# A change to a kernel

A Trainium2 kernel in Tile. Each change is traced through the code before it is run; then its result is given, and at the end why.

## The inputs

From the reference program:

~~~python
D_MODEL = 1024
BATCH = 1
SEQ = 1024
DEPTH = 1
CHUNK = 128
GM_GROUPS = 8
GM_WIDTH = 512
GM_GROUP_DIM = GM_WIDTH // GM_GROUPS
N_HEADS = 8
N_KV_HEADS = 2
HEAD_DIM = 64
Q_PER_KV = N_HEADS // N_KV_HEADS
Q_WIDTH = N_HEADS * HEAD_DIM
KV_WIDTH = N_KV_HEADS * HEAD_DIM
WINDOW = 128
BLOCK = 128
N_BRANCH = 2
D_FF = ((-(-8 * D_MODEL // 3) + 255) // 256) * 256
IN_WIDTH = 2 * GM_WIDTH + Q_WIDTH + 2 * KV_WIDTH + N_BRANCH * D_MODEL
N_MOD = 6
EPS = 1e-6
NEG_INF = -1e30
kernel_name = "hybrid_gmlp_swa_alibi_adaln_encoder"
_drawn_inputs = setup_inputs
def setup_inputs(seed: int = 0) -> dict:
    key = jax.random.key(seed)
    ks = jax.random.split(key, 20)
    f32 = jnp.float32
    def nrm(k, shape, scale):
        return jax.random.normal(k, shape, f32) * scale
    def gain(k, shape):
        return 1.0 + 0.02 * jax.random.normal(k, shape, f32)
    L, D = DEPTH, D_MODEL
    return {
        "x": nrm(ks[0], (BATCH, SEQ, D), 1.0),
        "c": nrm(ks[1], (BATCH, D), 1.0),
        "w_ada": nrm(ks[2], (L, D, N_MOD * D), 0.5 * D ** -0.5),
        "b_ada": nrm(ks[3], (L, N_MOD * D), 0.02),
        "norm1_g": gain(ks[4], (L, D)),
        "w_in": nrm(ks[5], (L, D, IN_WIDTH), D ** -0.5),
        "gm_v_g": gain(ks[6], (L, GM_WIDTH)),
        "gm_w_s": nrm(ks[7], (L, GM_GROUPS, CHUNK, CHUNK), CHUNK ** -0.5),
        "gm_b_s": gain(ks[8], (L, GM_GROUPS, CHUNK)),
        "q_norm_g": gain(ks[9], (L, HEAD_DIM)),
        "k_norm_g": gain(ks[10], (L, HEAD_DIM)),
        "attn_sink": nrm(ks[11], (L, N_HEADS), 0.5),
        "w_a": nrm(ks[12], (L, GM_WIDTH, D), GM_WIDTH ** -0.5),
        "w_b": nrm(ks[13], (L, Q_WIDTH, D), Q_WIDTH ** -0.5),
        "w_o": nrm(ks[14], (L, D, D), D ** -0.5),
        "norm2_g": gain(ks[15], (L, D)),
        "w_ffn_in": nrm(ks[16], (L, D, 2 * D_FF), D ** -0.5),
        "w_ffn_out": nrm(ks[17], (L, D_FF, D), D_FF ** -0.5),
    }
def setup_inputs(seed=0):
    import zlib
    import numpy as np
    out = dict(_drawn_inputs(seed))
    spreads = {}
    factors = {'b_ada': 2.792,
     'norm1_g': 8.0,
     'gm_v_g': 8.0,
     'gm_b_s': 8.0,
     'q_norm_g': 8.0,
     'k_norm_g': 8.0,
     'attn_sink': 8.0,
     'norm2_g': 8.0}
    for name, (base, spread) in spreads.items():
        noise = np.random.default_rng([zlib.crc32(name.encode()), seed]).standard_normal(out[name].shape)
        drawn = base * np.exp(spread * noise) if base else spread * noise
        out[name] = __import__('jax').numpy.asarray(drawn.astype(out[name].dtype))
    for name, factor in factors.items():
        out[name] = (out[name] * factor).astype(out[name].dtype)
    return out
~~~

## The kernel

This version passes the check below. Parts that the changes do not touch are left out, as marked.

~~~python
from contextlib import ExitStack
import concourse.bass as bass
import concourse.tile as tile
from concourse import mybir
from concourse.masks import make_identity
from concourse._compat import with_exitstack
F32 = mybir.dt.float32
F32R = mybir.dt.float32r
BF16 = mybir.dt.bfloat16
AF = mybir.ActivationFunctionType
ALU = mybir.AluOpType
AX = mybir.AxisListType
PSUM = bass.MemoryType.PSUM
P = 128
D = 1024
S = 1024
KT = D // P
HALF = 512
# ... lines 19 to 56 left out
):
# ... lines 58 to 70 left out
    V, A, G, T = (Engine(e) for e in (nc.vector, nc.scalar, nc.gpsimd, nc.tensor))
    pool = lambda name, bufs=1, **kw: tc.tile_pool(name=name, bufs=bufs, **kw)
    const = ctx.enter_context(pool("const"))
    wpool = ctx.enter_context(pool("wpool", 3))
    hpool = ctx.enter_context(pool("hpool", 4))
    mid = ctx.enter_context(pool("mid", 8))
    t2 = ctx.enter_context(pool("t2", 4))
# ... lines 78 to 88 left out
    def at_bank():
        return psum.tile([P, 512], F32, tag="at", name=nm("at"))
    def tmp(dt=F32):
        return t2.tile([P, 512], dt, tag="t2", name=nm("t2"))
    def stream(tag):
        return t2.tile([P, 512], F32, tag=tag, name=nm(tag), bufs=2)
# ... lines 95 to 113 left out
    def after(ins, prev):
        if prev is not None:
# ... lines 116 to 124 left out
    def unit(src, eng=None, raw=None):
        r = raw if raw is not None else raw_unit(src)
        h = wpool.tile([P, UNIT], F32R, tag="wh", name=nm("wh"))
        l = wpool.tile([P, UNIT], F32R, tag="wl", name=nm("wl"))
        A.copy(h, r)
        (eng or V).tensor_tensor(l, r, h.bitcast(F32), op=ALU.subtract)
        return h, l
    def mm3(out, a, b, first, last):
        T.matmul(out, a[0], b[0], start=first, stop=False)
        T.matmul(out, a[0], b[1], start=False, stop=False)
        T.matmul(out, a[1], b[0], start=False, stop=last)
    ident = const.tile([P, P], F32, tag="ident", name="ident")
    make_identity(nc, ident)
    identr = const.tile([P, P], F32R, tag="identr", name="identr")
    V.tensor_copy(identr, ident)
    ones = const.tile([P, P], F32, tag="ones", name="ones")
    V.memset(ones, 1.0)
    zeros = const.tile([P, P], F32R, tag="zeros", name="zeros")
    V.tensor_scalar(zeros, ones, 0.0, None, op0=ALU.mult)
    nhalf = const.tile([P, 16], F32, tag="nhalf", name="nhalf")
    V.memset(nhalf, -0.5)
    epsc = const.tile([P, 1], F32, tag="epsc", name="epsc")
    V.memset(epsc, EPS)
    cc = const.tile([P, 72], F32, tag="cc", name="cc")
    bada, g1c, g2c, bsT = cc[:, :48], cc[:, 48:56], cc[:, 56:64], cc[:, 64:72]
    badap = const.tile([P, 48], F32, tag="badap", name="badap")
# ... lines 151 to 155 left out
    def silu_rows(crow):
        pcs = [at_bank() for _ in range(2)]
# ... lines 158 to 163 left out
    mod = const.tile([P, 48], F32, tag="mod", name="mod")
    acc_mod = const.tile([P, 48], F32, tag="acc_mod", name="acc_mod")
    SH1, SC1, GT1, SH2, SC2, GT2 = (8 * i for i in range(6))
# ... lines 167 to 171 left out
    def ada_end(col, gain=None):
        o = mod[:, col : col + 1]
        if gain is None:
# ... lines 175 to 191 left out
    x0d, x1sd, pd = rows_d(KT, "x0d"), rows_d(KT, "x1sd"), rows_d(KT, "pd", 2048)
# ... lines 193 to 208 left out
    def bias_base():
        d0, d1 = tmp()[:, :384], tmp()[:, :384]
# ... lines 211 to 213 left out
        V.tensor_tensor(d0, d0, d1, op=ALU.max)
        V.tensor_scalar(d1, d0, float(P), NEG, op0=ALU.is_gt, op1=ALU.mult)
# ... lines 216 to 223 left out
    def open_bank(bank, one, zero):
        T.matmul(bank, zero, one.unsqueeze(1).to_broadcast([P, 4, P]), start=True, stop=False)
# ... lines 226 to 229 left out
    def col_rstd(ss, n, r):
        pt = at_bank()
# ... lines 232 to 234 left out
    def spread(r, n):
        bc = at_bank()
# ... lines 237 to 242 left out
    rcol = [const.tile([P, 5], F32, tag=f"rcol{i}", name=f"rcol{i}") for i in range(4)]
    def sumsq(src, first, ss):
        if first:
            A.activation(ss, src, AF.Square)
        else:
            q = tmp()
            A.activation(q, src, AF.Square)
            V.tensor_tensor(ss, ss, q, op=ALU.add)
    def modulate(src, rb, k, sc, sh, hH, hL, dst):
        shift = mod[:, sh + k : sh + k + 1]
        V.scalar_tensor_tensor(out=dst, in0=src, scalar=mod[:, sc + k : sc + k + 1], in1=rb,
                               op0=ALU.mult, op1=ALU.mult)
        A.activation(hH, dst, AF.Identity, bias=shift)
        V.scalar_tensor_tensor(out=hL, in0=dst, scalar=shift, in1=hH.bitcast(F32),
                               op0=ALU.add, op1=ALU.subtract)
    def split(src, dh, dl, eng=None):
        A.copy(dh, src)
        (eng or V).tensor_tensor(dl, src, dh.bitcast(F32), op=ALU.subtract)
    def kv_norms(banks, n):
        ms = sm(10, "kms")
        i = 0
        for bk, w in banks:
            m = w // 256
            kk = tmp()[:, : 2 * P].rearrange("p (t c) -> p t c", c=P)
# ... lines 267 to 289 left out
    def k_transpose(i, kds):
        n = len(kds)
        pt = at_bank()
# ... lines 293 to 297 left out
        cols = slice(i * P, (i + n) * P)
        A.copy(kbuf[:, 0, :, cols], src)
        V.tensor_tensor(kbuf[:, 1, :, cols], src, kbuf[:, 0, :, cols].bitcast(F32), op=ALU.subtract)
    def q_norm(q):
        qq = tmp()
        A.activation(qq, q, AF.Square)
        ms = sm(NH, "qms")
        V.tensor_reduce(out=ms, in_=qq.rearrange("p (h d) -> p h d", d=HD), axis=AX.X, op=ALU.add)
# ... lines 306 to 311 left out
        V.tensor_tensor(q3, q3, r.unsqueeze(2).to_broadcast([P, NH, HD]), op=ALU.mult)
# ... lines 313 to 322 left out
    def q_transpose(qhls, qdst):
        for g, qhl in enumerate(qhls):
            pt = at_bank()
# ... lines 326 to 328 left out
            A.copy(qdst[:, g * 4 : g * 4 + 4, :], pt.rearrange("p (h t) -> p h t", t=P))
# ... lines 330 to 334 left out
    def scores(b, koff, kv, qs):
        lo, nsb, c0 = window(b, koff)
        n = nsb * P
        kc = slice(lo * P, lo * P + n)
        nmx = sm(QPK, "nmx")
        lbs = []
        for j in range(QPK):
            h = kv * QPK + j
            ps = at_bank()
            T.matmul(ps[:, :n], qs[:, h, :], kbuf[:, 0, kv, kc], start=True, stop=False)
            T.matmul(ps[:, :n], qs[:, h, :], kbuf[:, 1, kv, kc], start=False, stop=True)
            lb = attp.tile([P, 384], F32, tag="lb", name=nm("lb"), bufs=8)[:, :n]
            V.tensor_tensor_reduce(
                out=lb, in0=ps[:, :n], in1=bias[:, h, c0 : c0 + n], op0=ALU.add,
                op1=ALU.min, scale=-1.0, scalar=nsink[:, h : h + 1], accum_out=nmx[:, j : j + 1],
# ... lines 350 to 352 left out
    def exps(lbs, nmx, es, kv):
        V.tensor_tensor(es, sinkb[:, kv * QPK : (kv + 1) * QPK], nmx, op=ALU.add)
        den = sm(QPK, "den")
        for j in range(QPK):
            act[0] = after(A.activation(lbs[j], lbs[j], AF.Exp, bias=nmx[:, j : j + 1], scale=-1.0,
# ... lines 358 to 361 left out
        V.tensor_tensor(den, den, es, op=ALU.add)
# ... lines 363 to 365 left out
    def transposed(lbs):
        pts = []
        for c in range(0, lbs[0].shape[-1], P):
            pt = at_bank()
# ... lines 370 to 376 left out
    def values(b, koff, kv, pts, vts, i, oH, oL):
        lo = window(b, koff)[0]
        po = at_bank()
# ... lines 380 to 384 left out
        rows = slice(kv * HD, (kv + 1) * HD)
        rest = slice((1 - kv) * HD, (2 - kv) * HD)
        o = stream("xs")[rows, :]
        A.copy(o, po[rest, :])
        V.tensor_tensor(o, po[rows, :], o, op=ALU.add)
        cols = slice(i * P, (i + 1) * P)
        split(o.rearrange("p (j t) -> p j t", t=P), oH[rows, :, cols], oL[rows, :, cols], G)
    EARLY = 6
    Q = HALF
    firsts, raw2 = {}, []
    def first_unit(i):
        r = raw_unit(w_gate[EARLY - 2 + i])
        h, l = (firsts[p][:, i * UNIT : (i + 1) * UNIT] for p in range(2))
        A.copy(h, r)
        V.tensor_tensor(l, r, h.bitcast(F32), op=ALU.subtract)
# ... lines 400 to 414 left out
    def ada_load():
        if ada_queue:
            col, gain = ada_queue.pop(0)
            ada_ahead.append((col, gain, raw_unit(w_ada2[col - GT1])))
    def ada_next(more=True):
        if not ada_ahead:
            return
        col, gain, r = ada_ahead.pop(0)
# ... lines 423 to 427 left out
    def ada_half_load(tag="hs"):
        if ada_queue:
            col, gain = ada_queue.pop(0)
            t = [stream(tag) for _ in range(2)]
            for i in range(2):
                load(t[i], w_ada2[col - GT1][:, i * 512 : (i + 1) * 512])
            ada_halves.append((col, gain, t))
    def ada_pair_load():
        i = ada_queue[0][0] - GT1
        t = midt(F32, 2)
        store(t, w_ada2[i : i + 2].rearrange("a p b -> p a b"))
        for j in range(2):
            col, gain = ada_queue.pop(0)
            ada_ahead.append((col, gain, t[:, j, :]))
    def ada_half(more=None):
        if not ada_halves:
            return
        col, gain, t = ada_halves.pop(0)
        part = sm(16, "part")[:, :1]
        for i, acc_col in enumerate((acc_mod[:, col : col + 1], part)):
            V.scalar_tensor_tensor(out=t[i], in0=t[i], scalar=1.0,
                                   in1=silu_c[:, i * 512 : (i + 1) * 512], op0=ALU.mult,
                                   op1=ALU.mult, accum_out=acc_col)
        added(acc_mod[:, col : col + 1], part)
        ada_end(col, gain)
        if more:
            ada_half_load(more)
    def x_rows(hf, k):
        return xT[k * P : (k + 1) * P, hf * HALF : (hf + 1) * HALF]
    def flat(t):
        return t.rearrange("p a b -> p (a b)")
    def added(dst, src):
        V.tensor_tensor(dst, dst, src, op=ALU.add)
    next_x = {}
    def x_square(i):
        if i == 0:
            next_x["ms"] = sm(8, "xms")
        t, c = i // 2, i % 2
        xk = stream("hs")
        load(xk, xr[t * P : (t + 1) * P, c * 512 : (c + 1) * 512])
        A.activation(xk, xk, AF.Square, accum_out=next_x["ms"][:, i : i + 1])
    def x_rstd():
        m = next_x["ms"].rearrange("p (t c) -> p t c", c=2)
# ... lines 471 to 478 stand in the diff
        if k < 4:
            chunk[name] = stream("hs" if name[0] == "a" else "xs")
            store(chunk[name], (x0d if name[0] == "a" else x1sd)[4 * int(name[1]) + k])
    def block_part(name, k, src, kind, bias=None):
        if k == 0:
            blk[name] = (kind(), kind())
        h, l = (x[:, k, :] for x in blk[name])
        if bias is None:
            A.copy(h, src)
            return lambda: V.tensor_tensor(l, src, h.bitcast(F32), op=ALU.subtract)
        A.activation(h, src, AF.Identity, bias=bias)
        return lambda: V.scalar_tensor_tensor(out=l, in0=src, scalar=bias, in1=h.bitcast(F32),
                                              op0=ALU.add, op1=ALU.subtract)
    def block_sums(k, part, kinds):
        c = slice(k, k + 1)
        a0, a1, b0, b1 = (chunk[x] for x in ("a0", "a1", "b0", "b1"))
# ... lines 495 to 524 stand in the diff
        gunits[d] = [unit(None, V, raws[d][0])]
    def gate_sums(d):
        r, b = raws[d]
        s1 = tmp()
        V.tensor_tensor(s1, b[:, :Q], b[:, Q:], op=ALU.add)
        added(b[:, :Q], r[:, :Q])
        added(r[:, :Q], s1)
        added(r[:, Q:], r[:, :Q])
        raws[d] = r, b, s1
    def begin_split(src, n=UNIT):
        h, l = (wpool.tile([P, UNIT], F32R, tag=x, name=nm(x)) for x in ("wh", "wl"))
        A.copy(h, src)
        return (h, l), lambda: V.tensor_tensor(l, src, h.bitcast(F32), op=ALU.subtract)
    def gate_prep_b(d):
        w, low = begin_split(raws[d][1])
        h, l, s1 = tmp(F32R), tmp(F32R), raws[d][2]
        A.copy(h, s1)
        gunits[d] += [w, None, (h, l)]
        return low, lambda: V.tensor_tensor(l, s1, h.bitcast(F32), op=ALU.subtract)
# ... lines 544 to 550 stand in the diff
        first = i in (0, 1, 3)
        if first:
            acc[d, b] = at_bank() if b == 2 else mm_bank()
        w, t, bank = gunits[d][u], blk[name], acc[d, b]
        for k in range(4):
            ks = slice(part * Q + k * P, part * Q + (k + 1) * P)
            for j, (p, q) in enumerate(((0, 0), (0, 1), (1, 0))):
                T.matmul(bank, w[p][:, ks], t[q][:, k, :], start=first and k + j == 0,
                         stop=k == 3 and j == 2, skip_group_check=True)
    gate_t, base_t, branch_t = {}, {}, {}
    def gate_evict(d, i):
        bank, g, c = acc[d, GSTEP[i][3]], gate_t.get(d), base_t.get(d)
        if i == 0:
            base_t[d] = stream("xs")
            A.copy(base_t[d], bank)
            gate_t[d] = midt(F32, 4)
        elif i == 2:
# ... lines 568 to 574 stand in the diff
        branch_t[d] = midt(F32, 4)
        store(flat(branch_t[d]), pd[d])
    def gating(d, hf=None, out=None):
        g, b = gate_t[d], branch_t[d]
        cs = slice(0, 4) if hf is None else slice(2 * hf, 2 * hf + 2)
        V.scalar_tensor_tensor(out=g[:, cs, :], in0=g[:, cs, :], scalar=1.0, in1=b[:, cs, :],
                               op0=ALU.add, op1=ALU.mult)
        for h in range(2) if hf is None else (hf,):
            o = g[:, 2 * h, :] if out is None or h else out
            V.tensor_tensor(o, g[:, 2 * h, :], g[:, 2 * h + 1, :], op=ALU.add)
            if out is None or h:
                store(md[h][d], o)
    def half(hf):
        base = hf * NT
        koff = 0 if hf == 0 else NT - 1
        if hf == 0:
            in_order[0] = True
            xt = [midt(F32, 1) for _ in range(3)]
            xt = [xt[k // 3][:, 0, k % 3 * 640 : (k % 3 + 1) * 640] for k in range(KT)]
            hl4 = midt(F32R, 16)
            base_bias = bias_base()
            build_bias(*base_bias, range(7))
            A.activation(sm(QPK, "es"), ones[:, :QPK], AF.Silu)
            crow = load_cond()
            for k in range(KT):
                load(xt[k], xT[k * P : (k + 1) * P, :640])
            r = ada_pair(0)
            wq0, wk0 = raw_unit(w_q[0]), raw_unit(w_kv[0])
            cond = silu_rows(crow)
            ss = ss_tile()
            sqs = [midt(F32, 1)[:, 0, :] for _ in range(3)]
            for k in range(KT):
                sq = sqs[k // 3][:, k % 3 * 640 : (k % 3 + 1) * 640]
                A.activation(sq, xt[k], AF.Square)
                if k:
                    V.tensor_tensor(ss, prev if k == 1 else ss, sq, op=ALU.add)
                prev = sq
                if k == 1:
                    silu_cond(cond)
                    V.tensor_scalar(badap, bada, 1.0, None, op0=ALU.add)
                    build_bias(*base_bias, range(7, NH))
            total = at_bank()
# ... lines 617 to 620 left out
            A.activation(root, total[:, : NT + 1], AF.Sqrt, scale=1.0 / D, bias=epsc)
            ada_dot(r[:, 0, :], SC1)
            ada_end(SC1, g1c[:, 0:1])
            ada_dot(r[:, 1, :], SH1)
            V.reciprocal(rcol[0], root)
            wq = unit(None, V, wq0)
            wk = [wpool.tile([P, UNIT], F32R, tag=x, name=nm(x)) for x in ("wh", "wl")]
            A.copy(wk[0], wk0)
# ... lines 629 to 631 left out
            A.copy(rb[:, :HALF], spread(rcol[0], NT))
            A.copy(rb[:, HALF:], spread(rcol[0][:, NT : NT + 1], 1))
# ... lines 634 to 639 left out
        kbk = [at_bank() for _ in range(3)]
# ... lines 641 to 646 left out
        for k in range(KT):
            if hf == 0:
                x = xt[k]
                h4 = hl4[:, k, :]
                sh = mod[:, SH1 + k : SH1 + k + 1]
                if 0 < k < KT - 1:
                    r = ada_pair(k + 1)
                V.scalar_tensor_tensor(out=x, in0=x, scalar=mod[:, SC1 + k : SC1 + k + 1], in1=rb,
                                       op0=ALU.mult, op1=ALU.mult)
                ada_end(SH1 + k)
                A.activation(hH[k // 4][:, k % 4, :], x[:, :HALF], AF.Identity, bias=sh)
                if k == 0:
                    V.tensor_tensor(wk[1], wk0, wk[0].bitcast(F32), op=ALU.subtract)
                A.activation(h4, x[:, HALF:], AF.Identity, bias=sh)
                A.activation(x[:, HALF:], x[:, HALF:], AF.Identity, bias=sh)
                G.tensor_tensor(hl4[:, KT + k, :], x[:, HALF:], h4.bitcast(F32), op=ALU.subtract)
                if 0 < k < KT - 1:
                    ada_dot(r[:, 0, :], SC1 + k + 1)
                V.scalar_tensor_tensor(out=hL[k // 4][:, k % 4, :], in0=x[:, :HALF], scalar=sh,
                                       in1=hH[k // 4][:, k % 4, :].bitcast(F32),
                                       op0=ALU.add, op1=ALU.subtract)
                if k < KT - 1:
                    ada_end(SC1 + k + 1, g1c[:, k + 1 : k + 2])
                    ada_dot(r[:, 1, :], SH1 + k + 1)
# ... lines 671 to 674 left out
            else:
                if k == 0:
                    wq, wk = early.pop(0), early.pop(0)
# ... lines 678 to 699 left out
            if hf == 1 and k in (2, 3):
                ada_half_load(("hs", "xs")[k % 2])
            elif hf == 1 and k > 3:
                ada_half(("hs", "xs")[k % 2] if k < 6 else None)
# ... lines 704 to 716 left out
        for t in range(NT):
            (V.tensor_copy if t % 2 else A.copy)(qraw[:, t, :], qps[t])
        kraw, banks = [], []
        for b in range(3):
            w = 512 if hf == 0 and b < 2 else 256
            r = attp.tile([P, 512], F32, tag="pt", name=nm("kraw"), bufs=6)
            (V.tensor_copy if b % 2 else A.copy)(r[:, :w], kbk[b][:, :w])
            banks.append((r, w))
            kraw += [r[:, i : i + 256] for i in range(0, w, 256)]
        def v_product(k):
            wv = wvs[k // 2]
            o = (k % 2) * 512
            for t in range(NT):
                cols = slice(t * P, (t + 1) * P)
                mm3(vps[t], (hH[k // 4][:, k % 4, cols], hL[k // 4][:, k % 4, cols]),
# ... lines 732 to 738 left out
        def prepare(eng=G):
            if srcs:
                units.append(unit(srcs.pop(0), eng))
        def begin_unit():
            r = raw_unit(srcs.pop(0))
            h, l = (wpool.tile([P, UNIT], F32R, tag=x, name=nm(x)) for x in ("wh", "wl"))
            A.copy(h, r)
            units.append((h, l))
            return lambda: V.tensor_tensor(l, r, h.bitcast(F32), op=ALU.subtract)
# ... lines 748 to 751 left out
        def gate_part(wg, pg, ks):
            for k in ks:
                kc = slice(k * P, (k + 1) * P)
                mm3(pg, (wg[0][:, kc], wg[1][:, kc]),
# ... lines 756 to 760 left out
        def u_filler(k, ts):
# ... lines 762 to 765 left out
            for t in ts:
                cols = slice(t * P, (t + 1) * P)
                mm3(ups[t], (hH[k // 4][:, k % 4, cols], hL[k // 4][:, k % 4, cols]),
                     (wu[0][:, o : o + 512], wu[1][:, o : o + 512]), k == 0, k == KT - 1)
            if k == KT - 1:
                for t in ts:
                    (V.tensor_copy if t % 2 else A.copy)(ut[:, t, :], ups[t])
# ... lines 773 to 782 left out
        def fill(n):
            for _ in range(n):
                if fillers:
                    f = fillers.pop(0)
                    f[0](*f[1:])
        if hf == 0:
            def x_spread():
                bc = spread(rcol[1], NT)
                next_x["rb"] = ss_tile()[:, :HALF]
                A.copy(next_x["rb"], bc)
            xks = {}
            def x_load(k):
                xks[k] = stream(("hs", "xs")[k % 2])
                load(xks[k], xT[k * P : (k + 1) * P, HALF:])
            def x_mod(k):
# ... lines 798 to 802 left out
                if k < KT:
                    xk = xks[k]
                    V.scalar_tensor_tensor(out=xk, in0=xk, scalar=mod[:, SC1 + k : SC1 + k + 1],
                                           in1=next_x["rb"], op0=ALU.mult, op1=ALU.mult)
                    store(x1sd[k], xk)
                    A.activation(h_next[0][k // 4][:, k % 4, :], xk, AF.Identity,
                                 bias=mod[:, SH1 + k : SH1 + k + 1])
                if k:
                    x_low(k - 1)
            def x_low(k):
                hi, lo = (t[k // 4][:, k % 4, :] for t in h_next)
                V.scalar_tensor_tensor(out=lo, in0=xks.pop(k),
                                       scalar=mod[:, SH1 + k : SH1 + k + 1],
                                       in1=hi.bitcast(F32), op0=ALU.add, op1=ALU.subtract)
# ... lines 817 to 872 left out
        vgs = [tmp() for _ in range(NT)]
# ... lines 874 to 877 left out
        for s in range(nw):
# ... lines 879 to 892 left out
            if s == nw - 1:
                for vg in vgs:
                    act[0] = after(A.activation(vg, vg, AF.Gelu_apprx_tanh), act[0])
                for t, vg in enumerate(vgs[:3]):
                    V.tensor_tensor_reduce(
                        out=stream("hs"), in0=vg, in1=vg, op0=ALU.mult, op1=ALU.add,
                        scale=1.0, scalar=0.0, accum_out=vr[:, t : t + 1])
# ... lines 900 to 902 left out
            if s == nw - 1:
                A.activation(stream("hs"), vgs[3], AF.Square, accum_out=vr[:, 3:])
# ... lines 905 to 914 left out
        for t, vg in enumerate(vgs):
            cs = slice(t * HD, (t + 1) * HD)
            v3 = vg.rearrange("p (g d) -> p g d", d=HD)
            A.activation(vH[:, :, cs], v3, AF.Identity, scale=vr[:, t : t + 1])
            V.scalar_tensor_tensor(
                out=vL[:, :, cs], in0=v3, scalar=vr[:, t : t + 1], in1=vH[:, :, cs].bitcast(F32),
                op0=ALU.mult, op1=ALU.subtract)
# ... lines 922 to 928 left out
        ws = units[8]
        for gp in range(GROUPS // 2):
            pg = at_bank()
            for e in range(2):
                g = 2 * gp + e
                wc = slice(g * P, (g + 1) * P)
                mm3(pg[:, e * 256 : (e + 1) * 256], (ws[0][:, wc], ws[1][:, wc]),
                    (vH[:, g, :], vL[:, g, :]), True, True)
            for e in range(2):
                g = 2 * gp + e
                uu = ut[:, :, g * HD : (g + 1) * HD]
                V.scalar_tensor_tensor(
                    out=uu, in0=pg[:, e * 256 : (e + 1) * 256].rearrange("p (n d) -> p n d", d=HD),
                    scalar=bsT[:, g : g + 1], in1=uu, op0=ALU.add, op1=ALU.mult,
                )
        def gate_act(pg):
            sg = tmp()
            A.activation(sg, pg, AF.Tanh, scale=0.5)
            return sg
        sgs = [gate_act(pg) for pg in gates0]
        prepare()
        for ct in range(4):
            pt = at_bank()
            for t in range(NT):
                T.transpose(pt[:, t * P : (t + 1) * P], ut[:, t, ct * P : (ct + 1) * P], ident)
            split(pt, gH[:, ct, :], gL[:, ct, :])
        gates = sgs
        wab = units[9:11]
        abr = [raw_unit(w_ab[2 + i]) for i in range(1 + hf)]
        early_raw = []
        jobs = []
        if hf == 0:
            ada_load()
            x_spread()
            x_load(0)
            x_load(1)
            jobs.extend((k, lambda k=k: x_mod(k)) for k in range(KT))
            jobs.append((7, lambda: x_mod(KT)))
        else:
            apool_ctx.close()
# ... lines 969 to 975 stand in the diff
        for d in range(KT):
            in_order[0] = d < 2
            if 0 < d < KT - 1:
                wab.append(unit(None, V, abr.pop(0)))
                if d + 2 + hf < KT:
                    abr.append(raw_unit(w_ab[d + 2 + hf]))
            elif d:
                if hf == 0:
                    early.append(unit(None, V, early_raw[0]))
                else:
                    gate_sums(2)
                    for low in gate_prep_b(2):
                        low()
            if hf and d == 5:
                gate_load(2)
            if hf and d == 6:
# ... lines 992 to 997 stand in the diff
                    mm3(pb, (wab[d][0][:, kc], wab[d][1][:, kc]), (t[0][:, k, :], t[1][:, k, :]),
                        k == 0, k == 3)
                if d < 2:
                    sg = gates.pop(0)
                    V.scalar_tensor_tensor(out=sg, in0=sg, scalar=1.0, in1=pb, op0=ALU.add,
                                           op1=ALU.mult)
                    ms.append(sg)
                else:
                    c = tmp()
                    A.copy(c, pb)
                    j = 2 * hf + br
                    nc.scalar.dma_start(pd[d][:, j * Q : (j + 1) * Q], c)
            if d < 2:
                V.tensor_tensor(ms[0], ms[0], ms[1], op=ALU.add)
                store(md[hf][d], ms[0])
            in_order[0] = False
            while jobs and jobs[0][0] <= d:
                jobs.pop(0)[1]()
            if hf == 0:
                ada_next(d < 4)
                if d > 5:
                    early_raw.append(raw_unit((w_q[0], w_kv[0])[d - 6]))
        if hf == 0:
# ... lines 1021 to 1026 stand in the diff
    m_src = {}
    def m_load(m, hf, k, t=None):
        m_src[k] = t = stream("hs") if t is None else t
        store(t, md[hf][k])
# ... lines 1031 to 1048 stand in the diff
        gate_step(d, 1)
        gate_evict(d, 1)
        gate_step(d, 2)
        gate_evict(d, 2)
        if d > 2:
            if last:
                m0.extend(m_tiles(midt))
                for k in range(2):
                    m_load(m0, 0, k)
                m_src[6] = tmp()
                gating(d - 1, None, m_src[6])
            else:
                gating(d - 1)
        if not last:
            branch_load(d + 1)
            ada_half("hs")
        gate_step(d, 3)
        gate_evict(d, 3)
        if not last:
            gate_prep_a(d + 1)
        else:
            wo_next = unit(w_o[0], V)
            for k in (0, 1):
                m_split(m0, k)
                m_load(m0, 0, k + 2)
        gate_step(d, 4)
        gate_evict(d, 4)
        if not last:
            gate_sums(d + 1)
            low_b, low_s = gate_prep_b(d + 1)
        else:
            m_split(m0, 6)
            for k in (2, 3):
                m_split(m0, k)
                m_load(m0, 0, k + 2)
            m_src[7] = tmp()
            gating(d, 0, m_src[7])
        gate_step(d, 5)
# ... lines 1087 to 1093 stand in the diff
    in_order[0] = False
    for k in (4, 5, 7):
        m_split(m0, k)
    gate_step(KT - 1, 6)
    gate_evict(KT - 1, 6)
    gating(KT - 1, 1)
    m = m0
    for hf in range(2):
        if hf == 1:
            h2[0] = [[hid(), hid()], [hid(), hid()]]
            x1B.extend([midt(F32, 4), midt(F32, 4)])
            h2m.extend([midt(F32, 4), midt(F32, 4)])
            for part in range(2):
                firsts[part] = flat(jt(F32R, 4))
        ss = ss_tile()[:, :HALF]
        def mod2(d):
            xk = stream("hs")
            load(xk, x1d[d * P : (d + 1) * P, :HALF])
            hi, lo = (t[d // 4][:, d % 4, :] for t in h2[0])
            modulate(xk, rb, d, SC2, SH2, hi, lo, h2m[d // 4][:, d % 4, :])
        for d in range(KT):
            wo = wo_next
            if d < KT - 1:
                wo_next = unit(w_o[d + 1])
            elif hf == 0:
                wo_next = unit(w_o[0])
            else:
                raw1 = raw_unit(w_gate[1])
                raw2.append(raw_unit(w_gate[2]))
            if hf == 1 and d == 6:
                early.append(unit(w_gate[0], V))
            in_order[0] = hf == 1 and d > 5
            if hf == 1 and d in (2, 4):
                early.append(first_unit(d // 2 - 1))
            xk = stream("xs")
            load(xk, x_rows(hf, d))
            pw = mm_bank()
            for k in range(KT):
                if hf == 1 and (d, k) == (1, 4):
                    col_rstd(sums[0], NT, rcol[2])
                if hf == 1 and (d, k) == (2, 6):
                    rb = spread(rcol[2], NT)
                kc = slice(k * P, (k + 1) * P)
                mm3(pw, (wo[0][:, kc], wo[1][:, kc]),
                    (m[k // 4][0][:, k % 4, :], m[k // 4][1][:, k % 4, :]), k == 0, k == KT - 1)
            if hf == 1:
                if d < 2:
                    ada_half(None if d else "hs")
                for i in {2: (0,), 3: (1, 2), 4: (3,), 5: (4,), 6: (5,), 7: (6,)}.get(d, ()):
                    mod2(i)
            x1 = tmp() if hf == 0 else x1B[d // 4][:, d % 4, :]
            V.scalar_tensor_tensor(out=x1, in0=pw, scalar=mod[:, GT1 + d : GT1 + d + 1], in1=xk,
# ... lines 1146 to 1174 left out
    B11, B21 = ((h2[0][0][q], h2[0][1][q]) for q in range(2))
    T1, T2 = ((fpt(f"{n}h"), fpt(f"{n}l")) for n in ("tt1", "tt2"))
    def split_low(src, h, l):
        V.tensor_tensor(l, src, h.bitcast(F32), op=ALU.subtract)
    def split2(src, h, l):
        A.copy(h, src)
# ... lines 1181 to 1186 left out
        h = wpool.tile([P, UNIT], F32R, tag="wh", name=nm("wh"))
# ... lines 1188 to 1203 left out
    def prep(f, u, part):
        g, r = RG[f], RU.get(f)
        if part == 0:
            if u == 1:
                V.tensor_tensor(ws[:, Q:], r[:, :Q], r[:, Q:], op=ALU.add)
                V.scalar_tensor_tensor(out=ws[:, :Q], in0=ws[:, Q:], scalar=-1.0, in1=g[:, :Q],
                                       op0=ALU.mult, op1=ALU.subtract)
            elif u == 2:
                V.tensor_tensor(ws[:, Q:], g[:, :Q], r[:, :Q], op=ALU.add)
                V.tensor_tensor(ws[:, :Q], g[:, Q:], ws[:, :Q], op=ALU.subtract)
            U[f, u] = wtiles(UNIT if u < 3 else Q)
            A.copy(U[f, u][0], (g, ws, ws, r[:, Q:])[u])
            return
        h, l = U[f, u]
        V.tensor_tensor(l, (g, ws, ws, r[:, Q:])[u], h.bitcast(F32), op=ALU.subtract)
# ... lines 1219 to 1222 left out
    STEPS = ((0, 0, "B11", "a", True), (0, 1, "B21", "b", True), (1, 0, "T2", "a", False),
             (1, 1, "T1", "c", True), (2, 1, "T3", "a", False), (2, 0, "B22", "c", False),
             (3, 0, "T4", "a", False))
    BLK = {"B11": B11, "B21": B21, "T1": T1, "T2": T2}
    banks, keep, hidden = {}, {}, {}
    def product(f, i):
        u, part, t, b, first = STEPS[i]
        t = BLK[t]
        if first:
            banks[f, b] = mm_bank() if b == "a" and f % 6 > 1 else at_bank()
        o = banks[f, b]
        w = U[f, u]
        for k in range(4):
            ks = slice(part * Q + k * P, part * Q + (k + 1) * P)
# ... lines 1237 to 1241 left out
    def plain_row(f):
        o = banks[f, "x"] = at_bank()
        w = U[f, 3]
        for part, t in enumerate((B11, B21)):
            for k in range(4):
                ks = slice(part * Q + k * P, part * Q + (k + 1) * P)
                for j, (p, q) in enumerate(((0, 0), (0, 1), (1, 0))):
                    T.matmul(o, w[p][:, ks], t[q][:, k, :], start=part + k + j == 0,
                             stop=part == 1 and k == 3 and j == 2)
    def hidden_tiles(f):
# ... lines 1252 to 1255 left out
        return [o[:, i * Q : (i + 1) * Q] for i in (2 * t, 2 * t + 1)]
    def evict_plain(f):
        V.tensor_tensor(hidden_tiles(f)[0], banks[f, "x"], keep[f, "s"], op=ALU.mult)
    def evict(f, i):
        a, b, c = (banks.get((f, x)) for x in "abc")
        e, t = divmod(f, 2)
        if i == 0:
            keep[f, "s"] = stream("hs") if f in (4, 5) else tmp()
            A.copy(keep[f, "s"], a)
# ... lines 1265 to 1268 left out
        elif i == 2:
            keep[f, "v"] = tmp() if f == 1 else stream("xs")
            A.copy(keep[f, "v"], a)
        elif i == 3:
            keep[f, "c"] = stream("xs")
            A.copy(keep[f, "c"], c)
# ... lines 1275 to 1288 left out
    def run_later(n):
        for _ in range(n):
            if later:
                later.pop(0)()
    def hidden_sums(f):
# ... lines 1294 to 1297 left out
        b = [o[:, i * Q : (i + 1) * Q] for i in range(4)]
        d = [n[:, i * Q : (i + 1) * Q] for i in range(4)]
        if t == 0:
            later.append(lambda: V.tensor_tensor(d[0], b[0], b[1], op=ALU.subtract))
            return
        pool_dma(tA[e], o)
        later.append(lambda: V.scalar_tensor_tensor(out=d[1], in0=d[0], scalar=-1.0, in1=b[3],
                                                    op0=ALU.mult, op1=ALU.subtract))
        later.append(lambda: V.tensor_tensor(d[2], b[3], b[1], op=ALU.subtract))
        later.append(lambda: (V.scalar_tensor_tensor(out=d[3], in0=d[1], scalar=-1.0, in1=b[2],
                                                     op0=ALU.mult, op1=ALU.subtract),
# ... lines 1309 to 1314 left out
    def out_sums(e, part):
        w = wo_raw[e]
        a11, a21, a12, a22 = (w[:, i * Q : (i + 1) * Q] for i in range(4))
        out, a, b = ((a22, a21, a22), (a21, a11, a21), (a11, a22, a11), (a12, a11, a12))[part]
        V.tensor_tensor(out, a, b, op=ALU.add)
        if part == 3:
            pool_dma(wS[e], w)
    X0, X1 = x1B
    SHA = lambda k: mod[:, SH2 + k : SH2 + k + 1]
    chain = []
    def scaled(x, k, col, rb):
        V.scalar_tensor_tensor(out=x[:, k, :], in0=x[:, k, :], scalar=mod[:, SC2 + col : SC2 + col + 1],
                               in1=rb, op0=ALU.mult, op1=ALU.mult)
    def low(src, t, k):
        V.tensor_tensor(t[1][:, k, :], src, t[0][:, k, :].bitcast(F32), op=ALU.subtract)
    def t1_sum(k):
        V.tensor_tensor(X0[:, k, :], h2m[0][:, k, :], X0[:, k, :], op=ALU.subtract)
        A.copy(T1[0][:, k, :], X0[:, k, :])
    def t2_sum(k):
        V.scalar_tensor_tensor(out=X0[:, k, :], in0=X1[:, k, :], scalar=SHA(k + 4),
                               in1=X0[:, k, :], op0=ALU.add, op1=ALU.add)
        A.copy(T2[0][:, k, :], X0[:, k, :])
    def t34_sum(q, k):
        m = h2m[q][:, k, :]
        V.scalar_tensor_tensor(out=m, in0=X0[:, k, :], scalar=SHA(k + 4 * q), in1=m,
                               op0=ALU.subtract, op1=ALU.subtract)
        A.copy(BLK[("T3", "T4")[q]][0][:, k, :], m)
    def b22_low(k):
        t = BLK["B22"]
        V.scalar_tensor_tensor(out=t[1][:, k, :], in0=X1[:, k, :], scalar=SHA(k + 4),
                               in1=t[0][:, k, :].bitcast(F32), op0=ALU.add, op1=ALU.subtract)
    def b22_high(k):
        A.activation(BLK["B22"][0][:, k, :], X1[:, k, :], AF.Identity, bias=SHA(k + 4))
    def chain_12(rb):
        for k in range(4):
# ... lines 1350 to 1352 left out
            if k:
                chain.append(lambda k=k: low(X0[:, k - 1, :], T2, k - 1))
            chain.append(lambda k=k: low(X0[:, k, :], T1, k))
            chain.append(lambda k=k: t2_sum(k))
        chain.append(lambda: low(X0[:, 3, :], T2, 3))
    def chain_rest():
        def new_block(name):
            if name == "B22":
# ... lines 1361 to 1365 left out
        for name, q in (("T3", 0), ("B22", None), ("T4", 1)):
            for k in range(4):
                if q is None:
                    chain.append(lambda k=k: (k or new_block("B22"), b22_low(k)))
                    continue
                chain.append(lambda k=k, q=q, name=name: (k or new_block(name), t34_sum(q, k)))
                if k:
                    chain.append(lambda k=k, q=q, name=name:
                                 low(h2m[q][:, k - 1, :], BLK[name], k - 1))
            if q is not None:
                chain.append(lambda q=q, name=name: low(h2m[q][:, 3, :], BLK[name], 3))
    def run_chain(n):
        for _ in range(n):
            if chain:
                chain.pop(0)()
# ... lines 1381 to 1392 left out
    def out_row(e, t, d):
        return w_out[2 * e + t][:, d * Q : (d + 1) * Q]
    def blk(x, i):
        return lambda e: x[e][:, i * Q : (i + 1) * Q]
    OUT = (
        (lambda e: out_row(e, 0, 0), blk(tA, 0), 1, True),
        (lambda e: out_row(e, 1, 0), blk(tA, 2), 1, False),
        (blk(wS, 1), blk(tB, 2), 0, True),
        (lambda e: out_row(e, 1, 1), blk(tB, 3), 0, False),
        (blk(wS, 3), blk(tB, 0), 1, True),
        (blk(wS, 0), blk(tB, 1), 1, False),
        (blk(wS, 2), blk(tA, 3), 1, False),
    )
    work = [(i, e) for i in range(7) for e in range(NP)]
    raws, ready = {}, {}
    outp = []
    def fetch(n):
        if n < len(work):
# ... lines 1411 to 1415 left out
            raws[n] = r
            dma(r[:, :Q], OUT[i][0](e))
            dma(r[:, Q:], OUT[i][1](e))
    def split_step(n):
        if n < len(work):
# ... lines 1421 to 1425 left out
            split2(raws[n], *ready[n])
    with tc.manual_schedule():
# ... lines 1428 to 1450 left out
        for f in range(1, EARLY):
            for i in range(2):
                if (f, i) == (1, 0):
                    continue
                product(f, i)
                if (f, i) == (3, 1):
                    U[0, 3] = wtiles()
                    A.copy(U[0, 3][0], RU[0])
# ... lines 1459 to 1509 left out
        acc = [[None, None], [None, None]]
        c1, e7, e4 = (midt(F32, 4) for _ in range(3))
        def load_acc(q, hf):
            acc[q][hf] = midt(F32, 4)
            pool_dma(acc[q][hf], x1d[q * HALF : (q + 1) * HALF, hf * HALF : (hf + 1) * HALF]
                .rearrange("(a p) t -> p a t", p=P))
        def put(q, hf, d):
            (dma if (q, hf) == (0, 1) else pool_dma)(
                outT[(4 * q + d) * P : (4 * q + d + 1) * P, hf * HALF : (hf + 1) * HALF],
                acc[q][hf][:, d, :])
        def finish(i, d, bank):
            gt = mod[:, GT2 + d : GT2 + d + 1]
            if i == 0:
                A.copy(c1[:, d, :], bank)
            elif i == 1:
                o = acc[0][0][:, d, :]
                V.scalar_tensor_tensor(out=o, in0=bank, scalar=gt, in1=o, op0=ALU.mult, op1=ALU.add)
                put(0, 0, d)
            elif i == 2:
                V.tensor_tensor(e7[:, d, :], bank, c1[:, d, :], op=ALU.add)
            elif i == 3:
                V.tensor_tensor(e4[:, d, :], bank, c1[:, d, :], op=ALU.add)
            elif i == 4:
                V.tensor_tensor(e4[:, d, :], e4[:, d, :], bank, op=ALU.subtract)
            elif i == 5:
                last5[d] = tmp()
                A.copy(last5[d], bank)
            else:
                o = acc[0][1][:, d, :]
                V.scalar_tensor_tensor(out=o, in0=bank, scalar=gt, in1=o, op0=ALU.mult, op1=ALU.add)
                put(0, 1, d)
        last5 = {}
        def finish_rest(i, d):
            if i == 3:
                o = acc[0][1][:, d, :]
                V.scalar_tensor_tensor(out=o, in0=c1[:, d, :], scalar=mod[:, GT2 + d : GT2 + d + 1],
# ... lines 1546 to 1549 left out
        def second_row(d):
            for hf, x in enumerate((e4, e7)):
                o = acc[1][hf][:, d, :]
# ... lines 1553 to 1556 left out
        V.tensor_scalar(ngt, mod[:, GT2 + 4 : GT2 + 8], -1.0, None, op0=ALU.mult)
        def step_mm(n, d):
# ... lines 1559 to 1561 left out
            ds, ts = slice(d * P, (d + 1) * P), slice(Q, 2 * Q)
# ... lines 1563 to 1566 left out
        for n, (i, e) in enumerate(work):
            _, _, b, first = OUT[i]
            if e == 0 and first:
                sets[b] = [at_bank() if b else mm_bank() for _ in range(4)]
# ... lines 1571 to 1648 left out
~~~

## The check

Each version is built for the chip and then run in the instruction-level simulator with its race detector on. The run must end, and the outputs must be finite and agree with the reference within bounds. A version can fail by a data race, a semaphore race, a deadlock, NaN or inf, wrong values, a read of memory that it has not written, or a refusal by the build. The simulator fills memory that was never written with NaN and refuses most reads of bytes that still belong to an earlier tile. Tile gives a tile its slot at its first write; tiles of one tag take their slots in the order in which the code first writes them, while other ready work may be reordered; a deadlock over slots is found when the kernel is built.

## Change 1, to the kernel above

~~~diff
--- before.py
+++ after.py
@@ -471,8 +471,7 @@
         s = sm(4, "xs4")
         V.tensor_tensor(s, m[:, :, 0], m[:, :, 1], op=ALU.add)
         rstd(s, NT, rcol[1])
-    shd = const.tile([P, 16], F32, tag="shd", name="shd")
-    dsh, nsh = shd[:, :4], shd[:, 4:8]
+    dsh = const.tile([P, 16], F32, tag="dsh", name="dsh")[:, :4]
     blk = {}
     chunk = {}
     def block_load(k, name):
@@ -495,30 +494,33 @@
         if part == 0:
             if k == 0:
                 V.tensor_tensor(dsh, mod[:, SH1 + 4 : SH1 + 8], mod[:, SH1 : SH1 + 4], op=ALU.subtract)
-                V.tensor_scalar(nsh, mod[:, SH1 + 4 : SH1 + 8], -1.0, None, op0=ALU.mult)
-            low = block_part("B21", k, a1, kinds[0], mod[:, SH1 + 4 + k : SH1 + 5 + k])
             V.tensor_tensor(b1, b1, b0, op=ALU.subtract)
-            low()
-            low = block_part("T3", k, b1, kinds[1], dsh[:, c])
-            low1 = block_part("B11", k, a0, kinds[0], mod[:, SH1 + k : SH1 + k + 1])
-            V.tensor_tensor(a1, a0, a1, op=ALU.subtract)
-            added(a1, b1)
-            low()
-            low = block_part("T4", k, a1, kinds[2])
-            low1()
-            low()
-            block_load(k + 1, "a1")
+            low3 = block_part("T3", k, b1, kinds[1], dsh[:, c])
+            V.tensor_tensor(b0, b0, a0, op=ALU.subtract)
+            low1 = block_part("T1", k, b0, kinds[1])
+            low3()
+            added(b1, a0)
+            low2 = block_part("T2", k, b1, kinds[1], mod[:, SH1 + 4 + k : SH1 + 5 + k])
+            if k < 3:
+                low1()
+            low2()
+            if k == 3:
+                low1()
+            block_load(k + 1, "b0")
+            for x in blk["B22"]:
+                A.activation(x[:, k, :], x[:, k, :].bitcast(F32), AF.Copy, scale=-1.0)
             return
-        V.tensor_tensor(b0, a0, b0, op=ALU.subtract)
-        low1 = block_part("T1", k, b0, kinds[1])
-        V.scalar_tensor_tensor(out=a0, in0=b1, scalar=-1.0, in1=a0, op0=ALU.mult, op1=ALU.subtract)
-        low = block_part("N2", k, a0, kinds[1], nsh[:, c])
+        low = block_part("B11", k, a0, kinds[0], mod[:, SH1 + k : SH1 + k + 1])
+        low1 = block_part("B21", k, a1, kinds[0], mod[:, SH1 + 4 + k : SH1 + 5 + k])
+        low()
         low1()
-        block_load(k + 1, "b0")
+        block_load(k + 1, "a0")
+        V.tensor_tensor(a1, b1, a1, op=ALU.subtract)
+        low = block_part("T4", k, a1, kinds[2])
+        block_load(k + 1, "b1")
         low()
-        block_load(k + 1, "b1")
-        block_load(k + 1, "a0")
-    raws, gunits, acc = {}, {}, {}
+        block_load(k + 1, "a1")
+    raws, gunits, acc, held = {}, {}, {}, []
     def gate_load(d):
         raws[d] = raw_unit(w_ga[d]), raw_unit(w_gb[d])
     def gate_prep_a(d):
@@ -544,7 +546,7 @@
     def gate_prep_c(d):
         gunits[d][2], low = begin_split(raws.pop(d)[0])
         return low
-    GSTEP = ((0, 0, "B11", 0), (1, 0, "T3", 1), (0, 1, "B21", 0), (2, 0, "N2", 2),
+    GSTEP = ((0, 0, "B11", 0), (1, 0, "T3", 1), (0, 1, "B21", 0), (2, 0, "T2", 2),
              (1, 1, "T4", 1), (3, 0, "T1", 2), (2, 1, "B22", 2))
     def gate_step(d, i):
         u, part, name, b = GSTEP[i]
@@ -568,7 +570,8 @@
             A.activation(g[:, 0, :], bank, AF.Tanh, scale=0.5)
         else:
             o = g[:, (3, None, 1, 1, 3, 2)[i - 1], :]
-            V.tensor_tensor(o, bank, o if i in (4, 5) else c, op=ALU.add)
+            x, op = (bank, ALU.add) if i in (1, 4) else (o if i == 5 else c, ALU.subtract)
+            V.tensor_tensor(o, x, (o if i == 4 else c) if x is bank else bank, op=op)
             if i > 3:
                 A.activation(o, o, AF.Tanh, scale=0.5 if i == 6 else -0.5)
     def branch_load(d):
@@ -969,7 +972,7 @@
             jpools.append(ffn_ctx.enter_context(pool("j", 6, reuse_waits="tile")))
             kinds = (lambda: midt(F32R, 4)), (lambda: jt(F32R, 4)), hid
             blk["B22"] = (hH[1], hL[1])
-            for x in ("a1", "b0", "b1", "a0"):
+            for x in ("b0", "a0", "b1", "a1"):
                 block_load(0, x)
             jobs.extend((2 * k + p, lambda k=k, p=p: block_sums(k, p, kinds))
                         for k in range(4) for p in range(2))
@@ -992,6 +995,9 @@
                 gate_prep_a(2)
             ms = []
             for br, t in ((1, (oH, oL)), (0, (gH, gL))):
+                if hf and d == KT - 1 and br == 0:
+                    held.append((wab[d], t))
+                    continue
                 pb = mm_bank()
                 for k in range(4):
                     kc = slice(br * Q + k * P, br * Q + (k + 1) * P)
@@ -1021,6 +1027,15 @@
             early.append(unit(None, V, early_raw[1]))
     half(0)
     half(1)
+    def held_projection():
+        w, t = held.pop()
+        pb = at_bank()
+        for k in range(4):
+            kc = slice(k * P, (k + 1) * P)
+            mm3(pb, (w[0][:, kc], w[1][:, kc]), (t[0][:, k, :], t[1][:, k, :]), k == 0, k == 3)
+        c = tmp()
+        A.copy(c, pb)
+        nc.scalar.dma_start(pd[KT - 1][:, 2 * Q : 3 * Q], c)
     m0 = []
     def m_tiles(kind):
         return [(kind(F32R, 4), kind(F32R, 4)) for _ in range(2)]
@@ -1031,18 +1046,41 @@
     def m_split(m, k):
         h, l = (x[:, k % 4, :] for x in m[k // 4])
         split(m_src.pop(k), h, l)
-    branch_load(2)
     ada_half_load()
     for d in range(2, KT):
         last = d == KT - 1
         in_order[0] = True
+        if d == 2:
+            low_c = gate_prep_c(d)
+            gate_step(d, 1)
+            low_c()
+            gate_load(d + 1)
+            gate_step(d, 3)
+            gate_step(d, 0)
+            gate_evict(d, 0)
+            held_projection()
+            gate_evict(d, 1)
+            gate_evict(d, 3)
+            gate_prep_a(d + 1)
+            gate_step(d, 4)
+            gate_evict(d, 4)
+            branch_load(d)
+            branch_load(d + 1)
+            gate_step(d, 2)
+            gate_evict(d, 2)
+            gate_sums(d + 1)
+            low_b, low_s = gate_prep_b(d + 1)
+            gate_step(d, 5)
+            gate_evict(d, 5)
+            low_b()
+            low_s()
+            ada_half("hs")
+            continue
         gate_step(d, 0)
         gate_evict(d, 0)
-        if d > 2:
-            gate_step(d - 1, 6)
+        gate_step(d - 1, 6)
         low_c = gate_prep_c(d)
-        if d > 2:
-            gate_evict(d - 1, 6)
+        gate_evict(d - 1, 6)
         low_c()
         if not last:
             gate_load(d + 1)
@@ -1087,7 +1125,7 @@
         gate_evict(d, 5)
         if not last:
             low_b()
-            if d in (3, 4, 5):
+            if d in (3, 4, 5, 6):
                 ada_half("hs")
             low_s()
             ada_half("hs" if d < KT - 2 else None)
~~~

### Trace

1. The diff, hunk by hunk.
 - Constants: `shd` becomes `dsh` ([P,16], same size) and `nsh` goes.
 - `block_sums`: T3, T1 and T2 are made in part 0, and B11, B21 and T4 in part 1. T1 changes sign, N2 becomes T2, and `blk["B22"]` (`hH[1]`, `hL[1]`) is negated in place. The streams "hs"/"xs" reload in another order.
 - `held` is a new list.
 - `GSTEP[3]` names T2.
 - `gate_evict` picks add or subtract.
 - Initial loads run b0, a0, b1, a1.
 - At hf 1, d 7, branch 0, the projection is skipped and `(wab[7], (gH, gL))` is stored in `held`.
 - `held_projection` uses one "at" bank, one `t2` tile and a DMA to `pd[7]`.
 - The gate loop gets a separate body for d == 2, and `branch_load(2)` moves into it.
 - `ada_half` also runs at d == 6.

2. Algebra of the blocks. Write B11 = a0+s0, B21 = a1+s1, B12 = b0+s0, B22 = b1+s1. Part 0 gives T3 = b1-b0+(s1-s0) = B22-B12. It gives T1 = b0-a0 = B12-B11. After `added(b1, a0)` it gives T2 = b1-b0+a0+s1 = B22-B12+B11. Part 1 gives T4 = b1-b0+a0-a1. The shift in `low3` uses b1 before `added(b1, a0)`, and `low3()` stands before it. Good.

3. Algebra of the evictions, with P1 = r0·B11, U1 = b0+r0 and U2 = r0+s1, where s1 here is the weight sum b0+b1.
 - i=1: x is `bank`, so g3 = bank1 + c.
 - i=3: x is c, so g1 = P1 - U2·T2.
 - i=4: g1 = bank1 + g1.
 - i=5: g3 - (U2·T2 + s1·T1), and the new T1 is the old one negated.
 - i=6: c - bank2, where the B22 term enters negated twice.
 Expanding g3: B11 cancels, B12 has coefficient -b0 and B22 has -b1, which is -C22 and matches the Tanh scale -0.5. The g2 expansion gives r0·B12 + r1·B22. The values agree with the old scheme.

4. Is `hH[1]` read by anyone who needs the positive value after the negation? The negation runs as jobs inside the d loop of hf 1. The printed readers of `hH` (`v_product`, `u_filler`, `gate_part`) precede it in the code, and the loop body reads only `oH/oL` and `gH/gL`. B22 is read at step 6 only. The negation of an F32R value is exact, and the output tile is F32R. ScalarE works SBUF to SBUF with an immediate scale. Closed on the printed lines.

5. Stream slots, "hs" and "xs" with 2 buffers each. For k=0, b0 and b1 hold "xs", and a0 and a1 hold "hs". `block_load(1,"b0")` follows `low1()`, the last reader of b0 for k < 3. Then `a0` reloads after B11's low, `b1` after `a1 = b1 - a1`, and `a1` after T4's low. Each reload follows the last reader of the slot it takes. At k = 3 `block_load` does nothing. Closed.

6. `jt` has 6 buffers: T3, T1 and T2 are two tiles each, 6 in all, as before with N2. B11 and B21 take 4 "mid" tiles, now at d = 1. No growth.

7. Weight slots. `wpool = pool("wpool", 3)`, and `unit` and `begin_split` both take tags "wh" and "wl" with no `bufs` of their own, so there are three slots per tag. First writes of "wh" in half 1:
 - d=5 appends wab[6].
 - d=6 appends wab[7] through `wab.append(unit(...))`, then `gate_prep_a(2)` makes G0. Live: wab[6], wab[7], G0 = 3.
 - d=7 calls `gate_prep_b(2)`, which makes G1 in wab[6]'s slot, free after the matmuls of d=6. Live: wab[7], G0, G1 = 3.
 So all three slots are taken as the loop ends. In the old code both branches of d=7 then read wab[7], which releases it before the gate loop.

8. Now wab[7] is kept: `held.append((wab[d], t))` and `continue`. Its last reader is the `mm3` inside `held_projection`. The d == 2 body starts with `low_c = gate_prep_c(d)`, whose `A.copy(h, src)` is the first write of a fourth "wh" tile, G2. Which slot can it get?
 - G0 is read by step 0 (u 0, B11) and step 2 (u 0, B21).
 - G1 is read by step 1 (u 1) and step 4 (u 1, part 1).
 - wab[7] is read by `held_projection`.
 The code order is prep_c, step 1, low_c, step 3, step 0, evict 0, `held_projection`, ..., step 4, ..., step 2.

9. Step 3 is `(2, 0, "T2", 2)`, and it reads `gunits[d][2]`, which is G2. So step 3 waits on G2's copy, and G2's copy waits on one of three releases, all later in the code than step 3.

10. Can the scheduler save it by running `held_projection` early, since its inputs are ready? `in_order[0] = True` is set for d == 2; what it enforces is in lines left out, so the question is tested without it. Step 3 has `first` true and b == 2, so `acc[d, b] = at_bank()` takes a tile of tag "at" and first writes it in its first matmul. `held_projection` has `pb = at_bank()`, the same tag, first written later in the code. Tiles of one tag are first written in code order, so pb's first matmul cannot precede step 3's first matmul. The cycle is closed: G2 copy waits for wab[7]'s release, that waits for the matmuls into pb, pb waits for the first write of acc[2,2] at step 3, and step 3 waits for G2.

11. Can G0 or G1 free a slot instead? G1 needs step 4, which reads T4 and G1 and adds into bank 1; its data do not need G2. Freeing it by reordering would need steps 1 and 4 to run before step 3. But evict 1 must read bank 1 between steps 1 and 4, and it needs `base_t[2]` and `gate_t[2]` from evict 0. Those come from step 0, whose bank is `mm_bank()`, possibly another tag. So with completely free reordering on TensorE this route is not closed by tags seen so far. Two things bear on it. The code sets `in_order[0] = True` precisely around these steps, and its name and toggling around every gate step point to a chain in code order. And evict 3 `V.tensor_tensor` stands before evict 4: evict 4 reads g1, which evict 3 writes from bank 2 of step 3. Evict 4 does not gate step 4's matmuls, though, so the escape would depend on a matmul 12 to 24 places later being hoisted over step 3. With the order flag on, it is not available. The same holds for G0 by step 2.

12. The "wl" tag repeats the count: wab[7] low, G0 low, G1 low are live, and `low_c()` writes a fourth before step 3. Same cycle.

13. Remaining places. `t2` with 4 buffers: h2, l2, s1 of d=3 and h3 make 4, and l3 is first written in `low_s()` after step 5, which frees h2 and l2. The held tile c is released by its DMA before s1. `branch_load(2)` follows the write of `pd[7]` and reads `pd[2]`. The extra `ada_half` at d=6 returns if the list is empty; the queue length is in lines left out.

14. Weighing. The arithmetic and the stream slots hold. The first fault met is the slot cycle on "wh": three live weight tiles, the fourth wanted by step 3, and the held one released only after step 3. It is found when the kernel is built. The only doubt is a reordering of step 4 or 2 ahead of step 3, against the `in_order` flag. The forecast is a deadlock.

Verdict before the run: it deadlocks (chance of passing: 6 in 100).

### Result

The version deadlocked.

~~~text
DeadlockException: Deadlock detected!
Tile wh_857_4163 (needed by I-4165, InstTensorCopy from kernel.py::66) is waiting for a slot of tag 'wh' of pool 'wpool' (bufs=3); all of that tag's slots are held by wh_840_4072, wh_842_4076, wh_849_4128.
Tile hs_878_4298 (needed by I-4300, InstDMACopy from kernel.py::111) is waiting for a slot of tag 'hs' of pool 't2' (bufs=2); all of that tag's slots are held by hs_855_4159, hs_856_4160.
If the tiles on a line above must be live at the same time, raise bufs= for their tag or give some of them another tag.
  line 1682, in kernel: with _tile.TileContext(nc) as tc:
~~~

## Trying a fix

Steps 7 to 10 found it: wh_857 is G2; wh_840, wh_842, wh_849 are wab[7], G0, G1; bufs=3. hs_878 only queues behind, at `ada_half("hs")`. The projection must precede `gate_prep_c`. Likewise `gate_prep_a(d + 1)` needs G1's slot, so it must follow step 4.

~~~diff
--- before.py
+++ after.py
@@ -1052,6 +1052,7 @@
         in_order[0] = True
         if d == 2:
+            gate_step(d, 1)
+            held_projection()
             low_c = gate_prep_c(d)
-            gate_step(d, 1)
             low_c()
             gate_load(d + 1)
@@ -1059,10 +1060,9 @@
             gate_step(d, 0)
             gate_evict(d, 0)
-            held_projection()
             gate_evict(d, 1)
             gate_evict(d, 3)
-            gate_prep_a(d + 1)
             gate_step(d, 4)
             gate_evict(d, 4)
+            gate_prep_a(d + 1)
             branch_load(d)
             branch_load(d + 1)
~~~

The held matmuls now release wab[7] before G2 is written, step 4 releases G1 before the next first unit, and step 2 releases G0 before the next second unit. Both weight tags stay at three in code order. The order of the `t2` tiles is kept, and `pb` now precedes the bank of step 3. The remaining risk is a fault in the left-out helpers or wrong values that the deadlock hid; a pass is likely. Chance of passing: 83 in 100.

The patched version passed the check.

The pass confirms the slot cycle. The patch cures it: `wab[7]` is free before G2's copy. Both musts go further than the run: "must precede `gate_prep_c`" (the places between `gate_prep_c` and step 3 were left untried) and "must follow step 4", a move no run tested alone. Given up is the projection's place behind steps 3 and 0, and `gate_prep_a(3)` no longer stands ahead of step 4. The patched version was not run on a chip.

## Why change 1 failed

The rule is Tile's: a tile takes its slot at its first write, and when all of its tag's slots are held it must wait until every access to one of the holders is done. Before the change both branches at `d == KT - 1` read `wab[7]` inside the loop of half 1. In the old gate loop step 0 stood before `gate_prep_c(d)`, and at `d == 2` no deferred reader stood behind step 3.

On a chip. The build stops while the instructions are being ordered, so no program exists and nothing reaches a chip.

The trace in hindsight. The forecast was right, by the right cause. Step 11 is false in "a matmul 12 to 24 places later": steps 3 and 0 and the held projection are 12 matmuls each, so step 4's first matmul stands 36 after step 3's first. It is also false in "toggling around every gate step": the flag is set once per pass of the loop, and `gate_step(KT - 1, 6)` stands after `in_order[0] = False`. Step 11 also leaned on the left-out meaning of `in_order` and on the unseen tag of `mm_bank()`; the result settles that no reordering saved this build. Step 12's 'wl' cycle is not in the message. The queue length in step 13 rested on left-out lines; the patched version, with the extra `ada_half` at d == 6, passed.

To carry over. When a change defers the last read of a tile past the first write of another tile of its tag, count the live tiles of that tag at that write. If they fill the slots, check that some release does not have to wait for a reader of the new tile, including through tags such as 'at' that the deferred work shares.
